# State-space scan, attention, memory attention and product-key experts in one layer

A Trainium2 kernel in Tile, and a series of changes to it. Each change is traced through the code, then its result is given.

The kernel normalises the input, runs a grouped state-space scan and causal attention side by side, mixes both, attends to a memory, and ends with a product-key expert layer. Most fp32 weights are split by load_split into a high and a low F32R half, and mm3 adds three products in PSUM. PLAN fixes the order in which attention heads, memory keys and values, and the gated output of the scan are written in the code. Tiles share slots by tag: b8 has ten, p8 and t4 have four each, and the PSUM tags g, s and a have two, two and four banks. Dependencies between tiles and the release of slots order the engines, and a few issue_after edges shape the expert phase.

## The inputs

The reference program's inputs, by name, type and shape:

~~~text
x: float32 [1, 512, 1024]
mem: float32 [1, 256, 1024]
norm_mix_g: float32 [1, 1024]
w_in: float32 [1, 1024, 2048]
att_q_g: float32 [1, 64]
att_k_g: float32 [1, 64]
rel_bias: float32 [1, 8, 192]
ssm_lam_re: float32 [1, 32, 64]
ssm_lam_im: float32 [1, 32, 64]
ssm_log_step: float32 [1, 32]
ssm_b_re: float32 [1, 32, 64, 16]
ssm_b_im: float32 [1, 32, 64, 16]
ssm_c_re: float32 [1, 32, 16, 64]
ssm_c_im: float32 [1, 32, 16, 64]
ssm_d: float32 [1, 32, 16]
ssm_w_glu: float32 [1, 512, 512]
ssm_b_glu: float32 [1, 512]
att_out_g: float32 [1, 512]
ssm_out_g: float32 [1, 512]
w_out: float32 [1, 1024, 1024]
norm_mem_g: float32 [1, 1024]
norm_memkv_g: float32 [1, 1024]
w_mem_q: float32 [1, 1024, 1024]
w_mem_k: float32 [1, 1024, 1024]
w_mem_v: float32 [1, 1024, 1024]
mem_q_g: float32 [1, 256]
mem_k_g: float32 [1, 256]
w_mem_o: float32 [1, 1024, 1024]
norm_peer_g: float32 [1, 1024]
w_peer_q: float32 [1, 1024, 2048]
peer_keys: float32 [1, 8, 2, 128, 128]
peer_u: float32 [1, 16384, 1024]
peer_v: float32 [1, 16384, 1024]
~~~

## The kernel

This version passes the check below. Parts that the changes do not touch are left out, as marked.

~~~python
from contextlib import ExitStack
import numpy as np
import concourse.bass as bass
import concourse.tile as tile
from concourse import mybir
from concourse.masks import make_identity
F32 = mybir.dt.float32
F32R = mybir.dt.float32r
BF16 = mybir.dt.bfloat16
FP16 = mybir.dt.float16
I32 = mybir.dt.int32
U32 = mybir.dt.uint32
AF = mybir.ActivationFunctionType
OP = mybir.AluOpType
AX = mybir.AxisListType
PSUM = bass.MemoryType.PSUM
DRAM = bass.MemoryType.DRAM
EPS = 1e-6
NEG = -1e30
NEG_BIG = -3.0e38
TWO_PI = 6.283185307179586
C1 = 6.28125
C2 = 0.0019350051879882812
C3 = TWO_PI - C1 - C2
MAGIC = 12582912.0
VEC = {}
_o = 0
for _n, _w in (("gatt", 4), ("gssm", 4), ("bglu", 4), ("gmq", 2), ("gmk", 2), ("gaq", 1), ("gak", 1),
               ("lstep", 16), ("lre", 16), ("lim", 16)):
    VEC[_n] = (_o, _w)
    _o += _w
NVEC = _o
NB8 = 10
PLAN = 'im012kK34g5v6V7'
POG = 0
LK = "g"
LV = "gv"
LO = "gv"
LM = "g"
LG = "v"
LQ = "g"
NSB = 3
NPT = 3
QT = 'ggaaagga'
NT_ = "s"
OT = "ss"
BANKS = {"g": 2, "s": 2, "a": 4}
class Ctx:
    pass
def setup(tc, es):
    c = Ctx()
# ... lines 52 to 54 left out
    pool = lambda n, **k: es.enter_context(tc.tile_pool(name=n, **k))
    c.cp, c.ps, c.wp, c.tp, c.dr = (pool("cp", bufs=1), pool("ps", bufs=1, space=PSUM), pool("wp", bufs=1),
                                    pool("tmp", bufs=2), pool("dr", bufs=1, space=DRAM))
    V, S, G, P = c.V, c.S, c.G, c.P
    c.ident = c.cp.tile([128, 128], F32, name="ident")
    make_identity(nc, c.ident)
    c.eps = c.cp.tile([128, 1], F32, name="eps")
    G.memset(c.eps, EPS)
    c.ones = c.cp.tile([128, 2], F32, name="ones")
    G.memset(c.ones, 1.0)
    c.mhalf = c.cp.tile([128, 4], F32, name="mhalf")
    G.memset(c.mhalf, -0.5)
    c.X0 = c.cp.tile([128, 1024], F32, name="X0")
    c.h2 = c.dr.tile([4, 128, 1024], F32, name="h2")
    def pst(tag, name):
        return c.ps.tile([128, 512], F32, tag="ps" + tag, name=name, bufs=BANKS[tag])
    def t2(name, w=512, dt=F32):
        return c.tp.tile([128, w], dt, tag="t2", name=name, bufs=6)
    def t4(name, dt=F32, w=1024):
        return c.tp.tile([128, w], dt, tag="t4", name=name, bufs=4)
    def small(name, shape, dt=F32, bufs=4):
        return c.tp.tile(shape, dt, tag=name, name=name, bufs=bufs)
    def p8(shape, name, dt):
        return c.cp.tile(shape, dt, tag="p8", name=name, bufs=4)
    def vc(name, i=None):
        o, w = VEC[name]
        return c.vec[:, o:o + w] if i is None else c.vec[:, o + i:o + i + 1]
    def load_split(src, leng=None):
        if isinstance(leng, str):
            c.alt += 1
            leng = None if leng[c.alt % len(leng)] == "v" else G
        sh = list(src.shape)
        raw = c.wp.tile(sh, F32, tag="wraw", name="wraw", bufs=3)
        nc.sync.dma_start(raw, src)
        hi = c.wp.tile(sh, F32R, tag="whi", name="whi", bufs=4)
        lo = c.wp.tile(sh, F32R, tag="wlo", name="wlo", bufs=4)
        S.activation(hi, raw, AF.Copy)
        leng = leng or V
        ins = leng.tensor_tensor(lo, raw, hi, op=OP.subtract).ins
        if leng is G:
            c.lo_ins = ins
        c.split_ins = ins
        return hi, lo
    def rpow(dst, src, scale):
        n = src.shape[1]
        v = small("rv", [128, 4])
        V.tensor_scalar(v[:, :n], src, scale, EPS, op0=OP.mult, op1=OP.add)
        G.tensor_tensor(dst, v[:, :n], c.mhalf[:, :n], op=OP.pow)
    def mm3(out, lhs, rhs, first, last):
        P.matmul(out, lhs[0], rhs[0], start=first, stop=False)
        P.matmul(out, lhs[0], rhs[1], start=False, stop=False)
        P.matmul(out, lhs[1], rhs[0], start=False, stop=last)
    def gemmT(out, src, XT, leng=None):
        w = load_split(src, leng)
        for k in range(8):
            mm3(out, [t[:, k] for t in w], [t(k) for t in XT], k == 0, k == 7)
    def gemmT2(outs, srcs, XT, halves, leng=None):
        ws = [load_split(s, leng) for s in srcs]
        for h in halves:
            t_ = slice(h * 256, h * 256 + 256)
            for out, w in zip(outs, ws):
                for k in range(8):
                    mm3(out[:, t_], [t[:, k] for t in w], [t(k)[:, t_] for t in XT], k == 0, k == 7)
    def gemmN(srcs, XT, blocks, evac, k0=0, leng=None):
        ws = [[load_split(s, leng or G) for s in col] for col in srcs]
        for b in blocks:
            for ct, col in enumerate(ws):
                pv = pst("g", "pv")
                nk = 2 * len(col)
                for k in range(nk):
                    mm3(pv, [t(k0 + k)[:, b * 128:(b + 1) * 128] for t in XT], [t[:, k % 2] for t in col[k // 2]],
                        k == 0, k == nk - 1)
                evac(b, ct, pv)
    def gemmK(srcs, XT, blocks, evac, tag="g", leng=None):
        pvs = [pst(tag, "pv") for _ in blocks]
        for i, s in enumerate(srcs):
            w = load_split(s, leng or G)
            for b, pv in zip(blocks, pvs):
                for k in range(2):
                    mm3(pv, [t(2 * i + k)[:, b * 128:(b + 1) * 128] for t in XT], [t[:, k] for t in w],
                        i == 0 and k == 0, i == len(srcs) - 1 and k == 1)
        for b, pv in zip(blocks, pvs):
            evac(b, 0, pv)
    def norm_T(src, blocks, gain, hl, keep=None, gb=None):
        if gb is None:
            gb = t4("gb")
            nc.sync.dma_start(gb, gain.partition_broadcast(128))
        for b in blocks:
            xn = t4("xn")
            ss = small("nss", [128, 2])
            S.activation(xn, src(b), AF.Square, accum_out=ss[:, 0:1])
            rpow(ss[:, 1:2], ss[:, 0:1], 1.0 / 1024)
            V.scalar_tensor_tensor(xn, src(b), ss[:, 1:2], gb, op0=OP.mult, op1=OP.mult)
            if keep:
                keep(b, xn)
            for half in range(2):
                pt = pst("s", "ntp")
                for q in range(4):
                    k = half * 4 + q
                    P.transpose(pt[:, q * 128:(q + 1) * 128], xn[:, k * 128:(k + 1) * 128], c.ident)
                pt3 = pt.rearrange("p (k t) -> p k t", k=4)
                hi, lo = hl[0].part(half, b), hl[1].part(half, b)
                S.activation(hi, pt3, AF.Copy)
                c.nt_ins = V.tensor_tensor(lo, pt3, hi, op=OP.subtract).ins
    for f in (pst, t2, t4, small, p8, vc, load_split, rpow, mm3, gemmT, gemmT2, gemmN, gemmK, norm_T):
        setattr(c, f.__name__, f)
    return c
class Rows:
    def __init__(self, make, name, w=512):
        self.make, self.name, self.w, self.n, self.tl = make, name, w, 2048 // w, {}
    def tile(self, i):
        if i not in self.tl:
            self.tl[i] = self.make([128, self.n, self.w], f"{self.name}{i}", F32R)
        return self.tl[i]
    def __call__(self, k):
        return self.tile(k // self.n)[:, k % self.n]
    def part(self, half, b):
        k = half * 4
        return self.tile(k // self.n)[:, k % self.n:k % self.n + 4, b * 128:(b + 1) * 128]
def pair(make, name, w=512):
    return Rows(make, name + "h", w), Rows(make, name + "l", w)
def front(tc, I, c):
    nc, V, S, G, P, cp, tp = c.nc, c.V, c.S, c.G, c.P, c.cp, c.tp
    pst, t2, t4, small, vc, rpow, mm3, gemmT, gemmN, norm_T = (
        c.pst, c.t2, c.t4, c.small, c.vc, c.rpow, c.mm3, c.gemmT, c.gemmN, c.norm_T)
    ident, ones, load_split = c.ident, c.ones, c.load_split
    with tc.tile_pool(name="f1", bufs=1) as f1:
        def b8(shape, name, dt=F32):
            return f1.tile(shape, dt, tag="b8", name=name, bufs=NB8)
        def fx(name, shape, dt=F32):
            return f1.tile(shape, dt, name=name)
        c.vec = fx("vec", [128, NVEC])
        xr = I["x"].rearrange("(b p) d -> b p d", p=128)
        def load_x(h, gb=None):
            for b in range(4):
                nc.sync.dma_start(h[b // 2][:, b % 2], xr[b])
                if b == 0 and gb is not None:
                    nc.sync.dma_start(gb, I["gmix"].partition_broadcast(128))
            return lambda b: h[b // 2][:, b % 2]
        gb = b8([128, 1024], "gb")
        h = [b8([128, 2, 1024], f"h{i}") for i in range(2)]
        x = load_x(h, gb)
        tab = b8([128, 8, 256], "tab")
        s5 = tab[:, 0:4].rearrange("p a (g c) -> p a g c", g=16)
        Bb = tab[:, 4:6].rearrange("p a (g c) -> p a g c", g=16)
        nci = tab[:, 6].rearrange("p (g c) -> p g c", g=16)
        AR = tab[:, 7, 0:128].rearrange("p (a g j) -> p a g j", a=2, g=16)
        XT = pair(c.p8, "XT")
        norm_T(x, range(4), None, XT, gb=gb)
        Us = c.dr.tile([4, 512, 128], F32, name="Us")
        Ug = b8([128, 16, 128], "Ug")
        pus = [pst("g", "pu") for _ in range(2)]
        c.gemmT2(pus, [I["w_u"][m] for m in range(2)], XT, (0, 1), G)
        nc.sync.dma_start(c.vec, I["vec"])
        nc.sync.dma_start(tab[:, 0:4], I["s5"])
        dsk = fx("dsk", [32, 16])
        nc.sync.dma_start(dsk, I["ssm_d"])
        for m in range(4):
            if m < 2:
                pu = pus[m]
            else:
                pu = pst("g", "pu")
                gemmT(pu, I["w_u"][m], XT, V)
            uT = t2("uT").rearrange("p (j c) -> p j c", j=4)
            S.activation(uT, pu.rearrange("p (c j) -> p j c", j=4), AF.Copy)
# ... lines 220 to 227 left out
        T = G.tensor_tensor
        def cmul(T, or_, oi, ar, ai, br, bi, t0, t1):
            T(t0, ar, br, op=OP.mult)
            T(t1, ai, bi, op=OP.mult)
            T(or_, t0, t1, op=OP.subtract)
            T(t0, ar, bi, op=OP.mult)
            T(t1, ai, br, op=OP.mult)
            T(oi, t0, t1, op=OP.add)
# ... lines 236 to 284 left out
        BB = c.X0.rearrange("p (a g c) -> p a g c", a=2, g=16)
# ... lines 286 to 291 left out
        def diag(T, dst, x, y, op):
            for a in range(2):
                r = slice(64 * a, 64 * a + 64)
                G.memset(dst[r, :, 64 * (1 - a):64 * (1 - a) + 64], 0.0)
                T(dst[r, :, r].rearrange("p g (j c) -> p g j c", j=4), x[r], y[r], op=op)
        def w4(n, g=16):
            return t4(n)[:, :g * 64].rearrange("p (g j c) -> p g j c", g=g, j=4)
# ... lines 299 to 315 left out
        def square_unit():
            V.tensor_tensor(s0, r4[:, 0], r4[:, 0], op=OP.mult)
            V.tensor_tensor(s1, r4[:, 1], r4[:, 1], op=OP.mult)
            V.tensor_tensor(nr, r4[:, 0], r4[:, 1], op=OP.mult)
            V.tensor_tensor(r4[:, 0], s0, s1, op=OP.subtract)
            V.tensor_scalar(r4[:, 1], nr, 2.0, None, op0=OP.mult)
            V.tensor_tensor(s0, r4[:, 0], r4[:, 0], op=OP.mult)
            V.tensor_tensor(s1, r4[:, 1], r4[:, 1], op=OP.mult)
            V.tensor_tensor(s0, s0, s1, op=OP.add)
            V.tensor_scalar(s0, s0, -0.5, 1.5, op0=OP.mult, op1=OP.add)
            V.tensor_tensor(r4[:, 0], r4[:, 0], s0, op=OP.mult)
            V.tensor_tensor(r4[:, 1], r4[:, 1], s0, op=OP.mult)
# ... lines 328 to 341 left out
        def make_Mn(hf):
            s_ = slice(hf * 8, hf * 8 + 8)
            T = V.tensor_tensor if hf == 0 else G.tensor_tensor
# ... lines 345 to 360 left out
        nc.sync.dma_start(id2, I["id2"])
        Kc = b8([32, 16, 128], "Kc")
        Mx = b8([128, 16, 128], "Mx")
        def local():
            G.memset(Mx, 0.0)
            dd = t4("dd")[:32, :512].rearrange("p (g a c) -> p g a c", g=16, a=2)
            shd = [32, 16, 2, 16]
            G.tensor_tensor(dd, id2.unsqueeze(1).broadcast_to(shd),
# ... lines 369 to 378 left out
            for a in range(2):
                for j in range(4):
                    r = 64 * a + 16 * j
                    (nc.sync if j % 2 else nc.scalar).dma_start(
                        Mx[r:r + 16, :, r:64 * a + 64], Kc[16 * a:16 * a + 16, :, 64 * a:64 * a + 64 - 16 * j])
        def min_T(hf, Mn):
            m_ = [t4("MT").rearrange("p (g n) -> p g n", g=8) for _ in range(2)]
            for h in range(2):
                for q in range(2):
                    pt = pst("a", "mtp")
                    for z in range(4):
                        P.transpose(pt[:, z * 128:(z + 1) * 128],
                                    Mn[h][:, q * 4 + z], ident)
                    S.activation(m_[h][:, q * 4:q * 4 + 4].rearrange("p a b -> p (a b)"), pt, AF.Copy)
            return m_
        XX = []
        def a2(name):
            return f1.tile([128, 512], F32, tag="asb", name=name, bufs=NSB)
        def p2(name):
            return f1.tile([128, 512], F32, tag="apt", name=name, bufs=NPT)
        def scan(q, MT):
            pb = [pst("s", "pb") for _ in range(2)]
            s_ = slice(q * 4, q * 4 + 4)
            v3 = lambda a: a.rearrange("p (g c) -> p g c", g=4)
            for h in range(2):
                for z in range(4):
                    P.matmul(pb[h][:, z * 128:(z + 1) * 128], MT[h][:, q % 2 * 4 + z], Ug[:, q * 4 + z], start=True, stop=True)
            X = t4("XX").rearrange("p (h g c) -> p h g c", h=2, g=4)
            XX.append(X)
            G.memset(X[:, :, :, 0:1], 0.0)
            br, bi = v3(pb[0]), v3(pb[1])
            tr, ti = Tr[:, s_], Ti[:, s_]
            x0, x1, zr_, zi_ = [v3(f(n_)) for n_, f in (("x0", p2), ("x1", p2), ("zr", a2), ("zi", a2))]
            V.tensor_tensor(x0, br, tr, op=OP.mult)
            V.tensor_tensor(x1, bi, ti, op=OP.mult)
            V.tensor_tensor(zr_, x0, x1, op=OP.add)
            V.tensor_tensor(x0, bi, tr, op=OP.mult)
            V.tensor_tensor(x1, br, ti, op=OP.mult)
            V.tensor_tensor(zi_, x0, x1, op=OP.subtract)
            for z in (zr_, zi_):
                for g in range(4):
                    V.tensor_tensor_scan(z[:, g], mag4[:, q * 4 + g:q * 4 + g + 1].broadcast_to([128, 128]), z[:, g], 0.0,
                                         op0=OP.mult, op1=OP.add)
            n_ = slice(0, 127)
            T = V.tensor_tensor
            T(x0, zr_, tr, op=OP.mult)
            T(x1, zi_, ti, op=OP.mult)
            T(X[:, 0, :, 1:128], x0[:, :, n_], x1[:, :, n_], op=OP.subtract)
            T(x0, zr_, ti, op=OP.mult)
            T(x1, zi_, tr, op=OP.mult)
            T(X[:, 1, :, 1:128], x0[:, :, n_], x1[:, :, n_], op=OP.add)
        def readout(q):
            py = pst("s", "py")
            for z in range(4):
                g = q * 4 + z
                X = XX[q]
                o = py[:, z * 128:(z + 1) * 128]
                P.matmul(o, Mx[:, g], Ug[:, g], start=True, stop=False)
                P.matmul(o, CAr[:, g], X[:, 0, z], start=False, stop=False)
                P.matmul(o, CAi[:, g], X[:, 1, z], start=False, stop=True)
            S.activation(Ug[:, q * 4:q * 4 + 4].rearrange("p g c -> p (g c)"), py, AF.Copy)
        yT = []
        def relay():
            Ys = c.dr.tile([32, 16, 4, 128], F32, name="Ys")
            for a in range(2):
                for j in range(4):
                    (nc.sync if j % 2 else nc.scalar).dma_start(
                        Ys.rearrange("(g a) ch j c -> a j ch g c", a=2)[a, j], Ug[64 * a + 16 * j:64 * a + 16 * j + 16])
            yT.append(b8([128, 4, 512], "yT"))
            nc.scalar.dma_start(yT[0], Ys.rearrange("(m g) ch j c -> (g ch) m (j c)", m=4))
        qk = [b8([128, 4, 512], n_) for n_ in ("qT", "kT")]
        gq8 = fx("gq8", [128, 1])
        V.tensor_scalar(gq8, vc("gaq", 0), 0.125, None, op0=OP.mult)
        ind = fx("ind", [128, 4, 8])
        nc.sync.dma_start(ind, I["ind"])
        sel, selr = t2("sel")[:8], f1.tile([8, 512], F32R, tag="bt", name="selr", bufs=2)
        nc.sync.dma_start(sel, I["sel"])
        V.tensor_copy(selr, sel)
        pns = []
        for i in range(2):
            pn = pst("a", "pn")
            for m in range(4):
                pq = pst("g", "pq")
                gemmT(pq, I["w_qk"][i * 4 + m], XT, G)
                sq = t2("sq")
                S.activation(sq, pq, AF.Square)
                S.activation(qk[i][:, m], pq, AF.Copy, scale=vc("gak", 0) if i else gq8)
                P.matmul(pn[:8], ind[:, m], sq, start=m == 0, stop=m == 3)
            pns.append(pn)
            if i == 0:
                local()
                MT = min_T(0, Mn)
                scan(0, MT)
            else:
                scan(1, MT)
                Mn = make_Mn(1)
                readout(0)
                readout(1)
                MT = min_T(1, Mn)
                scan(2, MT)
        rhl = []
        for pn in pns:
            vr, rs, nw = [t2(n_)[:8] for n_ in ("vr", "rs", "nw")]
            V.tensor_scalar(vr, pn[:8], 1.0 / 64, EPS, op0=OP.mult, op1=OP.add)
            S.activation(rs, vr, AF.Ln)
            S.activation(rs, rs, AF.Exp, scale=-0.5)
            V.tensor_tensor(nw, rs, rs, op=OP.mult)
            V.tensor_tensor(nw, nw, vr, op=OP.mult)
            V.tensor_scalar(nw, nw, -0.5, 1.5, op0=OP.mult, op1=OP.add)
            V.tensor_tensor(rs, rs, nw, op=OP.mult)
            rh, rl = t2("rh", 512, F32R)[:8], t2("rl", 512, F32R)[:8]
            V.tensor_copy(rh, rs)
            V.tensor_tensor(rl, rs, rh, op=OP.subtract)
            rhl.append((rh, rl))
        vN = b8([128, 4, 512], "vN")
        gemmN([[I["w_v"][i] for i in range(4)]], XT, range(4), lambda b, ct, p: S.activation(vN[:, b], p, AF.Copy), leng=V)
        scan(3, MT)
        readout(2)
        readout(3)
        relay()
        for i, (rh, rl) in enumerate(rhl):
            for m in range(4):
                pbc = pst("a", "pbc")
                P.matmul(pbc, selr[:, m * 128:(m + 1) * 128], rh, start=True, stop=False)
                P.matmul(pbc, selr[:, m * 128:(m + 1) * 128], rl, start=False, stop=True)
                V.tensor_tensor(qk[i][:, m], qk[i][:, m], pbc, op=OP.mult)
        M = []
        def mem_in():
            M.extend(pair(c.p8, "M", 256))
            me = c.p8([128, 2, 1024], "me", F32)
            nc.scalar.dma_start(me, I["mem"].rearrange("(b p) d -> p b d", p=128))
            norm_T(lambda b: me[:, b], range(2), I["gkv"], M)
        mkv = {}
        def mem_k(ct):
            if ct == 0:
                mkv["kN"] = b8([128, 2, 1024], "kN")
                mkv["ks"] = small("ks", [128, 2, 4], bufs=1)
            kN, ks = mkv["kN"], mkv["ks"]
            def ev(b, _, p):
                S.activation(kN[:, b, ct * 512:(ct + 1) * 512], p, AF.Copy)
                for e in range(2):
                    S.activation(t2("kj")[:, :256], p[:, e * 256:(e + 1) * 256], AF.Square,
                                 accum_out=ks[:, b, ct * 2 + e:ct * 2 + e + 1])
            c.gemmK([I["w_mk"][ct * 4 + i] for i in range(4)], M, range(2), ev, leng=LK)
            if ct == 0:
                return
            mkT = mkv["k"] = b8([128, 8, 256], "mkT")
            dg = []
            for b in range(2):
                rk = small("rk", [128, 4])
                rpow(rk, ks[:, b], 1.0 / 256)
                d_ = t2("dg").rearrange("p (h t) -> p h t", h=4)
                V.tensor_tensor(d_, ident.unsqueeze(1).broadcast_to([128, 4, 128]),
                                rk.unsqueeze(2).broadcast_to([128, 4, 128]), op=OP.mult)
                dg.append(d_)
            for hd in range(4):
                pk = pst("g", "pk")
                for m in range(2):
                    for b in range(2):
                        P.matmul(pk[:, m * 256 + b * 128:m * 256 + (b + 1) * 128], kN[:, b, hd * 256 + m * 128:hd * 256 + (m + 1) * 128],
                                 dg[b][:, hd], start=True, stop=True)
                for m in range(2):
                    S.activation(mkT[:, hd * 2 + m], pk[:, m * 256:(m + 1) * 256], AF.Copy, scale=vc("gmk", m))
        def mem_v(ct):
            if ct == 0:
                mkv["v"] = b8([128, 2, 1024], "mv")
            c.gemmK([I["w_mv"][ct * 4 + i] for i in range(4)], M, range(2),
                  lambda b, _, p: S.activation(mkv["v"][:, b, ct * 512:(ct + 1) * 512], p, AF.Copy), leng=LV)
        mix = pair(c.p8, "mix")
        rst = fx("rst", [128, 2, 4])
        def glu_in():
            yT.extend(b8([128, 4, 512], n, F32R) for n in ("yh", "yl"))
            S.activation(yT[0], yT[0], AF.Gelu)
            for m in range(4):
                S.activation(yT[1][:, m], yT[0][:, m], AF.Copy)
                V.tensor_tensor(yT[2][:, m], yT[0][:, m], yT[1][:, m], op=OP.subtract)
        def glu():
            yh, yl = yT[1:]
            sqs = t2("sqs")
            sg = [v.rearrange("p (m t) -> p m t", m=2) for v in (c.X0, t4("sg"))]
            for m in range(4):
                pz = pst("g", "pz")
# ... lines 561 to 566 left out
            for m in range(4):
                ssm = t2("ssm")
                V.tensor_tensor(ssm.rearrange("p (c j) -> p j c", j=4), sg[m // 2][:, m % 2].rearrange("p (j c) -> p j c", j=4),
                                yT[0][:, m].rearrange("p (j c) -> p j c", j=4), op=OP.mult)
                sq = t2("sq2") if m else sqs
                S.activation(sq, ssm, AF.Square)
                if m:
# ... lines 574 to 579 left out
            rpow(rst[:, 1], pss[:, 0:8].rearrange("p (b t) -> p b t", t=2)[:, :, 0], 1.0 / 512)
        att = b8([128, 4, 512], "att")
        def att_head(h):
            qT, kT = qk
            r_ = slice((h % 2) * 64, (h % 2) * 64 + 64)
            bt = f1.tile([128, 512], F32, tag="bt", name="bt", bufs=2)
            nc.sync.dma_start(bt, I["bt"][h])
            G.memset(bt[0:64, 448:512], NEG)
            po = pst("g" if h < POG else "s", "po")
            sm = small("asm", [128, 2, 4])
            for grp in ((3,), (2,), (0, 1)):
                pS = pst("a", "pS")
                sb = a2("asb")
                pt = p2("apt")
                o = 0
                for b in grp:
                    n = 128 * (b + 1)
                    P.matmul(pS[:, o:o + n], qT[r_, h // 2, b * 128:(b + 1) * 128], kT[r_, h // 2, :n], start=True, stop=True)
                    V.tensor_tensor_reduce(sb[:, o:o + n], pS[:, o:o + n], bt[:, 512 - n:512], -1.0, -NEG_BIG, OP.add, OP.min, sm[:, 0, b:b + 1])
                    c.exp_ins = S.activation(sb[:, o:o + n], sb[:, o:o + n], AF.Exp, bias=sm[:, 0, b:b + 1], scale=-1.0, accum_out=sm[:, 1, b:b + 1]).ins
                    o += n
                for kb in range(o // 128):
                    P.transpose(pS[:, kb * 128:(kb + 1) * 128], sb[:, kb * 128:(kb + 1) * 128], ident)
                V.tensor_copy(pt[:, :o], pS[:, :o])
                o = 0
                for b in grp:
                    for kb in range(b + 1):
                        P.matmul(po[:, b * 64:(b + 1) * 64], pt[:, o:o + 128], vN[:, kb, h * 64:(h + 1) * 64],
                                 start=kb == 0, stop=kb == b)
                        o += 128
            V.reciprocal(sm[:, 1], sm[:, 1])
            V.tensor_tensor(att[:, :, h * 64:(h + 1) * 64], po[:, :256].rearrange("p (b d) -> p b d", b=4),
                            sm[:, 1].unsqueeze(2).broadcast_to([128, 4, 64]), op=OP.mult)
        todo = {"m": mem_in, "i": glu_in, "g": glu, "k": lambda: mem_k(0), "K": lambda: mem_k(1), "v": lambda: mem_v(0), "V": lambda: mem_v(1)}
        for o in PLAN:
            att_head(int(o)) if o.isdigit() else todo[o]()
        sums = small("sums", [128, 4])
        for b in range(4):
            junk = t2("aj")
            S.activation(junk, att[:, b], AF.Square, accum_out=sums[:, b:b + 1])
            pT = pst("s", "paT")
            for k in range(4):
                P.transpose(pT[:, k * 128:(k + 1) * 128], att[:, b, k * 128:(k + 1) * 128], ident)
            for k in range(4):
                s_ = pT[:, k * 128:(k + 1) * 128]
                d_ = slice(b * 128, (b + 1) * 128)
                S.activation(mix[0](k)[:, d_], s_, AF.Copy, scale=vc("gatt", k))
                V.scalar_tensor_tensor(mix[1](k)[:, d_], s_, vc("gatt", k), mix[0](k)[:, d_], op0=OP.mult, op1=OP.subtract)
        rpow(rst[:, 0], sums, 1.0 / 512)
        x = load_x([b8([128, 2, 1024], f"h{i}") for i in range(2)])
        for part in (1, 0):
            def add(b, ct, p):
                o = x(b)[:, ct * 512:(ct + 1) * 512]
                V.scalar_tensor_tensor(o, p, rst[:, part, b:b + 1], o, op0=OP.mult, op1=OP.add)
            gemmN([[I["w_out"][ct * 4 + part * 2 + i] for i in range(2)] for ct in range(2)], mix, range(4), add, k0=part * 4, leng=LO)
        H = pair(c.p8, "H")
        norm_T(x, range(4), I["gmem"], H)
        mkT, mv = mkv["k"], mkv["v"]
        O = pair(b8, "O")
        def mem_head(hd):
            mq = t4("mq").rearrange("p (m t) -> p m t", m=2)
            pn = pst(NT_, "pmn")
            pqs = [pst(QT[hd * 2 + m], "pmq") for m in range(2)]
# ... lines 643 to 645 left out
            for m in range(2):
                pq = pqs[m]
                if hd:
                    gemmT(pq, I["w_mq"][hd * 2 + m], H, LQ)
                S.activation(sqs[m], pq, AF.Square)
                V.tensor_scalar(mq[:, m], pq, vc("gmq", m), None, op0=OP.mult)
            sq = sqs[0]
            V.tensor_tensor(sq, sq, sqs[1], op=OP.add)
# ... lines 654 to 658 left out
            yield
            pTs = t4("pTs").rearrange("p (m t) -> p m t", m=2)
            pTp = [pst("a", "pmT") for _ in range(2)]
            sm = small("msm", [128, 2, 4])
# ... lines 663 to 691 left out
        for part in range(2):
            def add(b, ct, p):
                o = x(b)[:, ct * 512:(ct + 1) * 512]
                V.tensor_tensor(o, p, o, op=OP.add)
            gemmN([[I["w_mo"][ct * 4 + part * 2 + i] for i in range(2)] for ct in range(2)], O, order, add, k0=part * 4, leng=LM)
        def keep0(b, xn):
            nc.scalar.dma_start(c.h2[b], x(b))
            if b == 0:
                V.tensor_copy(c.X0, xn)
        c.PT = pair(c.p8, "PT")
        norm_T(x, order, I["gpeer"], c.PT, keep0)
NT = 384
LEAD = 28
NSPILL = 8
FREE = 12
HOLD = 10
IOH = 2
ULV = (8,)
KS = 2
H0 = 2
SLACK = 4
WTP = 1
LATE = (6, 18, 30)
PREP = (1, 3)
GSC = 32768.0
ROWS = ((0, 1, 16), (1, 1, 8), (2, 2, 5), (4, 4, 3), (8, 8, 1))
NC_ = sum(n * w for _, n, w in ROWS)
IOX = bass.IndirectOffsetOnAxis
def peer(tc, I, c, out):
    nc, V, S, G, P = c.nc, c.V, c.S, c.G, c.P
    pst, t2, t4, mm3, ident, load_split, h2 = c.pst, c.t2, c.t4, c.mm3, c.ident, c.load_split, c.h2
    PTh, PTl = c.PT
    with tc.tile_pool(name="pp", bufs=1) as pp, tc.tile_pool(name="tq", bufs=2) as tq:
        def s8(shape, name):
            return pp.tile(shape, F32, tag="s8", name=name, bufs=4)
        def act_tile(name):
            return pp.tile([128, NT], F32, tag="act", name=name, bufs=LEAD + 3)
        keys = s8([128, 16, 128], "keys")
        nc.scalar.dma_start(keys, I["keys"])
        iob = pp.tile([128, NC_, 16], BF16, name="iob")
        ioz = pp.tile([128, 128, 2], FP16, name="ioz")
        def iota(t, n, w):
            with tc.issue_after(c.lo_ins):
                G.iota(t, pattern=[[1, n], [0, w]], base=0, channel_multiplier=0, allow_small_or_imprecise_dtypes=True)
        ORDER = (1, 2, 3, 0)
        top, ex = [pp.tile([128, 4, 8, 16], F32, name=n) for n in ("top", "ex")]
        gt = top
        gs = pp.tile([128, 4, 8], F32, name="gs")
        ei = pp.tile([128, 128], I32, name="ei")
        late = {}
        S0 = c.dr.tile([6, 128, NT], F32, name="S0")
# ... lines 743 to 768 left out
        def topk(h, scs, g):
            nb, b0 = len(scs[0]), (0, 2, 3)[g]
            tv = tq.tile([128, 2, nb, 16], F32, tag="tv", name="tv")
            ti = tq.tile([128, 2, nb, 16], U32, tag="ti", name="ti")
# ... lines 773 to 780 left out
            tf = tq.tile([128, 2, nb, 16], F32, tag="tf", name="tf")
            S.activation(tf[:, 0], ti[:, 0], AF.Copy, scale=128.0)
            S.activation(tf[:, 1], ti[:, 1], AF.Copy)
            ca = tq.tile([128, nb, NC_], F32, tag="ca", name="ca")
            cx = tq.tile([128, nb, NC_], F32, tag="cx", name="cx")
# ... lines 786 to 794 left out
            pi = tq.tile([128, nb, 16], U32, tag="pi", name="pi")
            pf = tq.tile([128, nb, 16], BF16, tag="pf", name="pf")
# ... lines 797 to 804 left out
            for b in range(nb):
                sh = [128, NC_, 16]
                eq = tq.tile(sh, BF16, tag="eq", name="eq")
                ev = pp.tile([128, 16, NC_], F32, tag="ev", name="ev", bufs=1)
# ... lines 809 to 811 left out
        def gates(g):
            r = ((0, 2), (2, 3), (3, 4))[g]
            r = slice(*r)
            gt_, gs_ = gt[:, r], gs[:, r]
            V.tensor_copy(gs_, gt_[:, :, :, 0])
            V.tensor_tensor(gt_, gt_, gs_.unsqueeze(3).broadcast_to(gt_.shape), op=OP.subtract)
            S.activation(gt_, gt_, AF.Exp)
            V.tensor_reduce(gs_, gt_, axis=AX.X, op=OP.add)
            V.reciprocal(gs_, gs_)
            V.tensor_tensor(gt_, gt_, gs_.unsqueeze(3).broadcast_to(gt_.shape), op=OP.mult)
            if g == 2:
                V.tensor_copy(ei, ex[:, 3].rearrange("p h k -> p (h k)"))
        def topk_late(h, g):
            if g == 2:
                for hs in (h * 2, h * 2 + 1):
                    if hs % 3 == 0:
                        late[1] = act_tile("sc0")
                        n = min(16 - hs, 3) * 128
                        nc.sync.dma_start(late[1][:, :n], S0[hs // 3, :, :n])
                    late[h, hs % 2, 1] = late[1][:, hs % 3 * 128:hs % 3 * 128 + 128]
            topk(h, [[late[h, s, g - 1]] for s in range(2)], g)
# ... lines 833 to 842 left out
        dots = pp.tile([128, 128], F32, name="dots")
        a0 = c.X0
        def gather_block():
            for k in range(128):
                ug = t4("ug")
                G.indirect_dma_start(out=ug, out_offset=None, in_=I["peer_u"], in_offset=IOX(ap=ei[:, k:k + 1], axis=0))
                V.scalar_tensor_tensor(ug, ug, 1.0, c.X0, op0=OP.mult, op1=OP.mult, accum_out=dots[:, k:k + 1])
# ... lines 850 to 855 left out
            for k in range(128):
                vg = t4("vg")
                G.indirect_dma_start(out=vg, out_offset=None, in_=I["peer_v"], in_offset=IOX(ap=ei[:, k:k + 1], axis=0))
                V.scalar_tensor_tensor(a0, vg, dots[:, k:k + 1], a0, op0=OP.mult, op1=OP.add)
                yield
            nc.sync.dma_start(out[0:128], a0)
        Wd = c.dr.tile([32, 128, 12, 4, 32], F32, name="Wd")
        prepared = {}
        def prepare(b):
# ... lines 865 to 874 left out
            iT = tq.tile([128, 64, 2, 2], FP16, tag="iT", name="iT")
            V.tensor_copy(iT.rearrange("p q a z -> p a q z"), pt[:, 0:256].rearrange("p (a q z) -> p a q z", a=2, z=2))
            gp = [tq.tile([128, 128], FP16, tag=f"gp{i}", name=f"gp{i}") for i in range(2)]
# ... lines 878 to 880 left out
        def build_w():
            for b in range(3):
                sh = [128, 4, 128, 2]
                for sb in range(4):
# ... lines 885 to 888 left out
                    for q in range(4):
                        AE = t4("oAE", FP16, 2048).rearrange("p (x i z) -> p x i z", x=8, z=2)
                        AE4 = AE.rearrange("p (q a) i z -> p q a i z", a=2)
                        A, E = AE4[:, :, 1], AE4[:, :, 0]
                        B = [t2(n, 1024, FP16).rearrange("p (q i z) -> p q i z", q=4, z=2) for n in ("oB0", "oB1")]
# ... lines 894 to 906 left out
                                                        start=i == 0, stop=i == 1).ins
                            for e in range(2):
                                S.activation(stg[e][:, :, q * 8 + hf * 4:q * 8 + hf * 4 + 4].rearrange("p i t -> p t i"),
                                             pw.rearrange("p (t i) -> p t i", t=4)[:, :, e * 64:e * 64 + 64], AF.Copy, scale=1.0 / GSC)
                            yield
                    for e in range(2):
                        nc.sync.dma_start(Wd[e * 16:e * 16 + 16, :, b * 4 + sb].rearrange("j i c t -> i j (c t)"),
                                          stg[e].rearrange("p (j c) t -> p j (c t)", c=4))
        acts = {}
        wts = {}
        UORDER = [*range(128 - NSPILL, 128), *range(128 - NSPILL)]
        Ad = c.dr.tile([NSPILL, 128, NT], F32, name="Ad")
        def u_steps(j):
            n = UORDER[j]
            w = load_split(I["ut"][n], G if j < FREE else V)
            pa = pst("s", "pa")[:, :NT]
            for k in range(8):
                mm3(pa, [t[:, k] for t in w], [PTh(k)[:, 128:], PTl(k)[:, 128:]], k == 0, k == 7)
                if k < 7 and (k + 1) % KS == 0:
                    yield
            a = act_tile("act")
            S.activation(a, pa, AF.Gelu)
            if j < NSPILL:
                nc.scalar.dma_start(Ad[j], a)
            else:
                acts[n] = a
            yield
        def u_phase(n):
            for _ in u_steps(n):
                pass
        acc = []
        def load_wt(i):
            wts[i] = wt = s8([128, 12, 128], "wt")
            nc.scalar.dma_start(wt, Wd[i].rearrange("i s c t -> i s (c t)"))
        def v_phase(n):
            if not acc:
                acc.extend(pst("a" if i < 4 else "g", "acc") for i in range(6))
            if n == 0:
                load_wt(0)
            wt = wts[n // 4]
            v = load_split(I["pv"][n])
            a = acts.pop(n)
            ah = t2("ah", NT, F32R)
            al = t2("al", NT, F32R)
            z = n % 4
            V.tensor_tensor(a.rearrange("p (s t) -> p s t", t=32), a.rearrange("p (s t) -> p s t", t=32),
                            wt[:, :, z * 32:z * 32 + 32], op=OP.mult)
            c.ah_ins = S.activation(ah, a, AF.Copy).ins
            if n % 4 == WTP and n + 4 < 128:
                with tc.issue_after(c.ah_ins):
                    load_wt(n // 4 + 1)
            if 0 <= n + 3 - (128 - NSPILL) < NSPILL:
                with tc.issue_after(c.ah_ins):
                    acts[n + 3] = act_tile("act")
                    nc.scalar.dma_start(acts[n + 3], Ad[n + 3 - (128 - NSPILL)])
            c.v_ins = V.tensor_tensor(al, a, ah, op=OP.subtract).ins
            for b in range(3):
                for (l, r) in ((ah, 0), (ah, 1), (al, 0)):
                    for d in range(2):
                        P.matmul(acc[b * 2 + d], l[:, b * 128:(b + 1) * 128], v[r][:, d * 512:(d + 1) * 512],
                                 start=n == 0 and l is ah and r == 0, stop=n == 127 and l is al)
        gw = build_w()
        gg = gather_block()
        prepare(0)
        prepare(1)
        for n in range(FREE):
            u_phase(n)
        steps = (None for n in range(FREE, LEAD + NSPILL) for _ in u_steps(n))
        done = 0
        for q in range(96):
            next(gw)
            if q in LATE:
                i = LATE.index(q)
                with tc.issue_after(c.w_ins):
                    gates(1) if i == H0 else topk_late(8 - H0 + i, 1)
            with tc.issue_after(c.pw_ins):
                while done < (q + 1) * (8 // KS) * (LEAD + NSPILL - FREE) // 96:
                    next(steps)
                    done += 1
# ... lines 986 to 989 left out
        for n in range(128):
            if n + LEAD + NSPILL < 128:
                u_phase(n + LEAD + NSPILL)
            v_phase(n)
            if 1 <= n < 9:
# ... lines 995 to 1003 left out
            if n > HOLD:
                due += 256 * (2 if n + LEAD + NSPILL < 128 else 1) / (256 - LEAD - NSPILL - 2 * HOLD - SLACK)
            while due >= 1:
                due -= 1
# ... lines 1008 to 1011 left out
        for b in range(3):
            for d in range(2):
                o = res[b // 2][:, b % 2, d * 512:(d + 1) * 512]
                V.tensor_tensor(o, acc[b * 2 + d], o, op=OP.add)
                (nc.scalar if d else nc.sync).dma_start(out[(b + 1) * 128:(b + 2) * 128, d * 512:(d + 1) * 512], o)
def lay(inputs):
    def c(a):
        return np.ascontiguousarray(a)
    def wT(w):
        k = w.shape[0] // 128
        return c(w.reshape(k, 128, w.shape[1] // 128, 128).transpose(2, 1, 0, 3))
    def wN(w):
        return c(w.reshape(w.shape[0] // 256, 2, 128, w.shape[1] // 512, 512).transpose(3, 0, 2, 1, 4)
                 .reshape(-1, 128, 2, 512))
    def col(v):
        return v.reshape(-1, 128).T
    i = {k: np.asarray(v) for k, v in inputs.items()}
    w_in = i["w_in"][0]
    st = lambda v: v.reshape(16, 2, 64).transpose(1, 2, 0).reshape(128, 16)
    two = lambda v: np.concatenate([v, v]).reshape(128, 1)
    vec = np.concatenate([
# ... lines 1033 to 1056 left out
def body(tc, I, out):
    I["pv"] = I["peer_v"].rearrange("(c i) d -> c i d", c=128)
    with ExitStack() as es:
        c = setup(tc, es)
        front(tc, I, c)
        peer(tc, I, c, out)
def kernel(**inputs):
# ... lines 1064 to 1067 left out
    for name, a in lay(inputs).items():
        arrays[f"in_{name}_dram"] = a
        I[name] = nc.dram_tensor(f"in_{name}_dram", a.shape, mybir.dt.from_np(a.dtype), kind="ExternalInput").ap()
    out = nc.dram_tensor("out_0_dram", (512, 1024), F32, kind="ExternalOutput").ap()
# ... lines 1072 to 1076 left out
~~~

## The check

Each version is built for the chip and then run in the instruction-level simulator with its race detector on. The run must end, and the outputs must be finite and agree with the reference within bounds. A version can fail by a data race (a PSUM bank conflict among them), a semaphore race, a deadlock, NaN or inf, wrong values, a read of memory that it has not written, or a refusal by the build. The simulator fills memory that was never written with NaN and refuses most reads of bytes that still belong to an earlier tile. Tile gives a tile its slot at its first write; tiles of one tag take their slots in the order in which the code first writes them, while other ready work may be reordered; a deadlock over slots is found when the kernel is built.

## Change 1, to the kernel above

~~~diff
--- before.py
+++ after.py
@@ -31,9 +31,9 @@
     _o += _w
 NVEC = _o
 NB8 = 10
-PLAN = 'im012kK34g5v6V7'
+PLAN = 'mk0s12iK34g5v6V7'
 POG = 0
-LK = "g"
+LK = "v"
 LV = "gv"
 LO = "gv"
 LM = "g"
@@ -135,7 +135,7 @@
                         i == 0 and k == 0, i == len(srcs) - 1 and k == 1)
         for b, pv in zip(blocks, pvs):
             evac(b, 0, pv)
-    def norm_T(src, blocks, gain, hl, keep=None, gb=None):
+    def norm_T(src, blocks, gain, hl, keep=None, gb=None, xn=None):
         if gb is None:
             gb = t4("gb")
             nc.sync.dma_start(gb, gain.partition_broadcast(128))
@@ -492,10 +492,7 @@
             rhl.append((rh, rl))
         vN = b8([128, 4, 512], "vN")
         gemmN([[I["w_v"][i] for i in range(4)]], XT, range(4), lambda b, ct, p: S.activation(vN[:, b], p, AF.Copy), leng=V)
-        scan(3, MT)
         readout(2)
-        readout(3)
-        relay()
         for i, (rh, rl) in enumerate(rhl):
             for m in range(4):
                 pbc = pst("a", "pbc")
@@ -507,7 +504,9 @@
             M.extend(pair(c.p8, "M", 256))
             me = c.p8([128, 2, 1024], "me", F32)
             nc.scalar.dma_start(me, I["mem"].rearrange("(b p) d -> p b d", p=128))
-            norm_T(lambda b: me[:, b], range(2), I["gkv"], M)
+            gx = c.p8([128, 2, 1024], "gx", F32)
+            nc.scalar.dma_start(gx[:, 0], I["gkv"].partition_broadcast(128))
+            norm_T(lambda b: me[:, b], range(2), None, M, gb=gx[:, 0], xn=gx[:, 1])
         mkv = {}
         def mem_k(ct):
             if ct == 0:
@@ -610,7 +609,11 @@
             V.reciprocal(sm[:, 1], sm[:, 1])
             V.tensor_tensor(att[:, :, h * 64:(h + 1) * 64], po[:, :256].rearrange("p (b d) -> p b d", b=4),
                             sm[:, 1].unsqueeze(2).broadcast_to([128, 4, 64]), op=OP.mult)
-        todo = {"m": mem_in, "i": glu_in, "g": glu, "k": lambda: mem_k(0), "K": lambda: mem_k(1), "v": lambda: mem_v(0), "V": lambda: mem_v(1)}
+        def scan_out():
+            scan(3, MT)
+            readout(3)
+            relay()
+        todo = {"s": scan_out, "m": mem_in, "i": glu_in, "g": glu, "k": lambda: mem_k(0), "K": lambda: mem_k(1), "v": lambda: mem_v(0), "V": lambda: mem_v(1)}
         for o in PLAN:
             att_head(int(o)) if o.isdigit() else todo[o]()
         sums = small("sums", [128, 4])
~~~

The change moves scan(3, MT), readout(3) and relay into a scan_out step run after mem_in, mem_k(0) and att_head(0), puts LK's splits on Vector, and gives norm_T an xn parameter and mem_in a gx tile. Two things are to be checked: whether the t4 slots suffice for norm_T's xn tiles while MT awaits scan_out, and whether the b8 slots suffice for kN and att before relay.

The t4 tag has four slots. MT holds two until scan(3, MT), and readout(2), kept in place, ends XX[2]. norm_T gets gb and writes no t4 gain, while its `xn = t4("xn")` still replaces the argument, so two blocks take the other two slots. The t4 slots suffice.

The b8 tag has NB8 = 10 slots. When att_head(0) comes to write att, Ug, Mx, qT, kT, vN and kN hold six. CAr, CAi, Tr and Ti, whose allocation is left out, are each read as 16 groups of 128 columns, which is b8's size, and p8, the other tag of that size, was full of XT when they were made; with them all ten are held. Tr and Ti end in scan(3, MT), and Ug, Mx, CAr and CAi end after it. qT, kT and vN serve later heads. kN ends in mem_k(1), where two g banks serve four pk, and the copies that free them write mkT, a b8 tile first written after att.

scan(3, MT) needs pb[0] and pb[1] together, both s banks, since br is read again after bi. One bank is po of att_head(0), freed only by the V.tensor_tensor into att. So att waits for scan, scan for po and po for att.

Verdict: it deadlocks.

Result: the version deadlocked.

~~~text
DeadlockException: Deadlock detected!
Tile bt_1898 (needed by I-1899, InstDMACopy from kernel.py::585) is waiting for a slot of tag 'bt' (without tag= or offset=, a tile's tag is its name) of pool 'f1' (bufs=2); all of that tag's slots are held by bt_1660, bt_1711.
Tile pb_1600 (needed by I-1605, InstMatmult from kernel.py::405) is waiting for a slot of tag 'pss' of pool 'ps' (bufs=2); all of that tag's slots are held by pb_1599, po_1551.
Tile att_1413 (needed by I-1598, InstTensorTensor from kernel.py::610) is waiting for a slot of tag 'b8' of pool 'f1' (bufs=10); all of that tag's slots are held by CAi_461, CAr_460, Mx_658, Ti_512, Tr_511, Ug_184, kN_1462, kT_660, qT_659, vN_1237.
[cut]
~~~

## Change 2, to the kernel above

~~~diff
--- before.py
+++ after.py
@@ -459,7 +459,7 @@
             pn = pst("a", "pn")
             for m in range(4):
                 pq = pst("g", "pq")
-                gemmT(pq, I["w_qk"][i * 4 + m], XT, G)
+                gemmT(pq, I["w_qk"][i * 4 + m], XT, V)
                 sq = t2("sq")
                 S.activation(sq, pq, AF.Square)
                 S.activation(qk[i][:, m], pq, AF.Copy, scale=vc("gak", 0) if i else gq8)
@@ -511,7 +511,7 @@
         mkv = {}
         def mem_k(ct):
             if ct == 0:
-                mkv["kN"] = b8([128, 2, 1024], "kN")
+                mkv["kN"] = c.p8([128, 2, 1024], "kN", F32)
                 mkv["ks"] = small("ks", [128, 2, 4], bufs=1)
             kN, ks = mkv["kN"], mkv["ks"]
             def ev(b, _, p):
~~~

The change computes the low halves of the w_qk weight splits on Vector instead of GpSimd and takes kN from the p8 tag instead of b8. Two things are to be checked: whether the four p8 slots can serve M, me, kN and the mix tiles that glu writes in code order, and whether c.lo_ins still names a suitable GpSimd instruction wherever issue_after reads it.

The four XT tiles fill p8, and their last readers are the w_v matmuls, before mem_in. M is a pair of width 256, so Rows makes one tile for each half. In code order me, the two M tiles and kN are first written next, which makes four. me ends in norm_T. kN ends with the pk matmuls of mem_k(1), and K stands before g in PLAN. Two M tiles and the two mix tiles of glu are again four. The mix tiles for k in 0..3 are written after PLAN, when mem_v(1) has ended M. The p8 slots suffice.

load_split sets c.lo_ins only under `if leng is G`, so the w_qk calls, which now pass V, leave it alone. Its printed reader is iota in peer, which runs after front. By then the eight w_mo splits with LM = "g" have set it anew, and any further assignment in load_split passes the same test. It therefore names a GpSimd tensor_tensor, and G.iota is queued behind an earlier instruction of its own engine.

Verdict: it passes the check.

Result: the version passed the check.

## Change 3, to the kernel above

~~~diff
--- before.py
+++ after.py
@@ -919,7 +919,7 @@
         def u_steps(j):
             n = UORDER[j]
             w = load_split(I["ut"][n], G if j < FREE else V)
-            pa = pst("s", "pa")[:, :NT]
+            pa = pst("g" if j % 2 and j < LEAD + NSPILL else "s", "pa")[:, :NT]
             for k in range(8):
                 mm3(pa, [t[:, k] for t in w], [PTh(k)[:, 128:], PTl(k)[:, 128:]], k == 0, k == 7)
                 if k < 7 and (k + 1) % KS == 0:
~~~

The change gives the pa tile of every odd early step in u_steps a PSUM bank of tag g instead of tag s. Two things are to be checked: whether every g-tagged pa is released by its Gelu before the g-tagged acc tiles are first written, and whether any g tile used around build_w can get a bank while a pa stays open across the yields of u_steps.

The bound LEAD + NSPILL is 36, so the g tiles belong to odd j from 1 to 35. The loop over FREE finishes j below 12. The other 24 go through steps: with KS = 2 each j yields three times inside the k loop and once at its end, so there are 96 steps. The while bound is (q + 1) * 4 * 24 // 96, or q + 1, and 96 trips run them all. Gelu stands before the fourth yield, and its act tag has 31 slots for the 28 tiles kept. The loop over v_phase starts u_phase at j = 36, on tag s. Every g-tagged pa thus has its Gelu before acc 4 and 5 take both g banks.

steps finishes one j before the next begins, so one pa is open at a time and holds one of two g banks. The other bank can serve any g tile traced between the yields, and the printed code shows none there that needs two banks at once. The PSUM page of the Trainium skill says a first matmul clears bits only in its own 2 KiB bank, so the open sum in pa survives. Its remaining matmuls need its own split, PTh and PTl, and issue_after queues them behind c.pw_ins, whose tile can use the other bank even if it is a g tile.

Verdict: it passes the check.

Result: the version passed the check.

## Change 4, on top of change 2

~~~diff
--- before.py
+++ after.py
@@ -33,7 +33,7 @@
 NB8 = 10
 PLAN = 'im012kK34g5v6V7'
 POG = 0
-LK = "g"
+LK = "v"
 LV = "gv"
 LO = "gv"
 LM = "g"
@@ -511,7 +511,7 @@
         mkv = {}
         def mem_k(ct):
             if ct == 0:
-                mkv["kN"] = c.p8([128, 2, 1024], "kN", F32)
+                mkv["kN"] = b8([128, 2, 1024], "kN")
                 mkv["ks"] = small("ks", [128, 2, 4], bufs=1)
             kN, ks = mkv["kN"], mkv["ks"]
             def ev(b, _, p):
~~~

The change computes the low halves of the w_mk weight splits on Vector instead of GpSimd and takes kN from the b8 tag again instead of p8. Two things are to be checked: whether the b8 slots suffice for kN beside the tiles live when mem_k(0) first writes it, and whether Vector can write the wlo tiles of gemmK without waiting on work that needs them.

NB8 is 10. scan(3, MT), readout(3) and relay stand in the code before PLAN starts, so the last readers of Tr, Ti, Mx, CAr, CAi and Ug precede mem_k(0), and none of them needs kN. PLAN then reaches i, m, 0, 1 and 2 before k. The live b8 tiles are yT[0], yh, yl, qT, kT, vN and att, which is seven. kN is the eighth, mkT in mem_k(1) the ninth and mv the tenth, even if kN and yT were never released. The b8 slots suffice.

With LK = "v" load_split turns the string into None and then into V. The Vector subtract reads raw, brought by DMA, and hi, written by Scalar. It needs one of four wlo slots, and each is freed by matmuls of the split four earlier. For mem_k(0) those are the w_v matmuls, which read XT, and for mem_k(1) those of mem_k(0), which read M; both write g banks, which Scalar copies and squares empty. Every one of these producers stands earlier in the code than the subtract that waits for it, so Vector waits for nothing that needs its result.

Verdict: it passes the check.

Result: the version passed the check.

## Change 5, to the kernel above

This one passes the check and is taken as given; later changes start from it.

~~~diff
--- before.py
+++ after.py
@@ -610,7 +610,11 @@
             V.reciprocal(sm[:, 1], sm[:, 1])
             V.tensor_tensor(att[:, :, h * 64:(h + 1) * 64], po[:, :256].rearrange("p (b d) -> p b d", b=4),
                             sm[:, 1].unsqueeze(2).broadcast_to([128, 4, 64]), op=OP.mult)
-        todo = {"m": mem_in, "i": glu_in, "g": glu, "k": lambda: mem_k(0), "K": lambda: mem_k(1), "v": lambda: mem_v(0), "V": lambda: mem_v(1)}
+        def scan_out():
+            scan(3, MT)
+            readout(3)
+            relay()
+        todo = {"s": scan_out, "m": mem_in, "i": glu_in, "g": glu, "k": lambda: mem_k(0), "K": lambda: mem_k(1), "v": lambda: mem_v(0), "V": lambda: mem_v(1)}
         for o in PLAN:
             att_head(int(o)) if o.isdigit() else todo[o]()
         sums = small("sums", [128, 4])
~~~

## Change 6, on top of change 5

~~~diff
--- before.py
+++ after.py
@@ -31,9 +31,9 @@
     _o += _w
 NVEC = _o
 NB8 = 10
-PLAN = 'im012kK34g5v6V7'
+PLAN = 'mk0s12iK34g5v6V7'
 POG = 0
-LK = "g"
+LK = "v"
 LV = "gv"
 LO = "gv"
 LM = "g"
@@ -135,12 +135,13 @@
                         i == 0 and k == 0, i == len(srcs) - 1 and k == 1)
         for b, pv in zip(blocks, pvs):
             evac(b, 0, pv)
-    def norm_T(src, blocks, gain, hl, keep=None, gb=None):
+    def norm_T(src, blocks, gain, hl, keep=None, gb=None, xn=None):
         if gb is None:
             gb = t4("gb")
             nc.sync.dma_start(gb, gain.partition_broadcast(128))
+        scratch = xn
         for b in blocks:
-            xn = t4("xn")
+            xn = t4("xn") if scratch is None else scratch
             ss = small("nss", [128, 2])
             S.activation(xn, src(b), AF.Square, accum_out=ss[:, 0:1])
             rpow(ss[:, 1:2], ss[:, 0:1], 1.0 / 1024)
@@ -459,7 +460,7 @@
             pn = pst("a", "pn")
             for m in range(4):
                 pq = pst("g", "pq")
-                gemmT(pq, I["w_qk"][i * 4 + m], XT, G)
+                gemmT(pq, I["w_qk"][i * 4 + m], XT, V)
                 sq = t2("sq")
                 S.activation(sq, pq, AF.Square)
                 S.activation(qk[i][:, m], pq, AF.Copy, scale=vc("gak", 0) if i else gq8)
@@ -492,10 +493,7 @@
             rhl.append((rh, rl))
         vN = b8([128, 4, 512], "vN")
         gemmN([[I["w_v"][i] for i in range(4)]], XT, range(4), lambda b, ct, p: S.activation(vN[:, b], p, AF.Copy), leng=V)
-        scan(3, MT)
         readout(2)
-        readout(3)
-        relay()
         for i, (rh, rl) in enumerate(rhl):
             for m in range(4):
                 pbc = pst("a", "pbc")
@@ -507,7 +505,9 @@
             M.extend(pair(c.p8, "M", 256))
             me = c.p8([128, 2, 1024], "me", F32)
             nc.scalar.dma_start(me, I["mem"].rearrange("(b p) d -> p b d", p=128))
-            norm_T(lambda b: me[:, b], range(2), I["gkv"], M)
+            gx = c.p8([128, 2, 1024], "gx", F32)
+            nc.scalar.dma_start(gx[:, 0], I["gkv"].partition_broadcast(128))
+            norm_T(lambda b: me[:, b], range(2), None, M, gb=gx[:, 0], xn=gx[:, 1])
         mkv = {}
         def mem_k(ct):
             if ct == 0:
~~~

The change runs scan_out from PLAN after mem_in, mem_k(0) and att_head(0), moves the w_qk and w_mk splits to Vector, and lets norm_T use gx as gain and scratch in mem_in. Two things are to be checked: whether gx[:, 1] keeps each block's values until its transposes have read them, and whether the b8 slots suffice for kN and att before relay.

mem_in passes gx[:, 1], and `xn = t4("xn") if scratch is None else scratch` binds it for both blocks. In each block S.activation and V.scalar_tensor_tensor write it and eight P.transpose calls read it. The Square of block 1 writes the same bytes, and the dependency on those reads holds it back. The values last long enough, and me, gx and two M tiles fit the four p8 slots.

mem_k(0) makes kN a b8 tile before att_head(0) writes att. Ug, Mx, CAr, CAi, Tr, Ti, qT, kT, vN and kN are then ten, with CAr, CAi, Tr and Ti counted by their b8 size of 16 groups of 128 columns, and NB8 is 10. The first six end only in scan_out, traced after this head, and later heads read qT, kT and vN. mem_k(1) could end kN, but its third pk needs a g bank, and both are emptied only into mkT, a b8 tile that comes after att.

In scan_out pb[0] takes one of two s banks, and pb[1] needs the one that po of att_head(0) holds. po is emptied only by the write of att, att needs a slot from one of the first six, and all of these end after pb[1] is read.

Verdict: it deadlocks.

Result: the version deadlocked.

~~~text
DeadlockException: Deadlock detected!
Tile bt_1896 (needed by I-1897, InstDMACopy from kernel.py::586) is waiting for a slot of tag 'bt' (without tag= or offset=, a tile's tag is its name) of pool 'f1' (bufs=2); all of that tag's slots are held by bt_1658, bt_1709.
Tile pb_1598 (needed by I-1603, InstMatmult from kernel.py::406) is waiting for a slot of tag 'pss' of pool 'ps' (bufs=2); all of that tag's slots are held by pb_1597, po_1549.
Tile att_1413 (needed by I-1596, InstTensorTensor from kernel.py::611) is waiting for a slot of tag 'b8' of pool 'f1' (bufs=10); all of that tag's slots are held by CAi_461, CAr_460, Mx_658, Ti_512, Tr_511, Ug_184, kN_1460, kT_660, qT_659, vN_1237.
[cut]
~~~
